# A change to a kernel

A Trainium2 kernel in raw Bass. Each change is traced through the code before it is run; then its result is given, and at the end why.

## The inputs

From the reference program:

~~~python
D_MODEL = 1024
BATCH = 1
SEQ = 128
DEPTH = 2
DEC_BATCH = 1
DEC_SEQ = 256
PAST_LEN = 128
GRID_W = 64
EPS = 1e-6
ATT_HEADS = 8
ATT_KV_HEADS = 2
HEAD_DIM = 64
ATT_GROUP = ATT_HEADS // ATT_KV_HEADS
ATT_W = ATT_HEADS * HEAD_DIM
KV_W = ATT_KV_HEADS * HEAD_DIM
ATT_COLS = ATT_W + 2 * KV_W
WINDOW = 128
BLK = 128
ROPE_BASE = 10000.0
RW_HEADS = 4
RW_HD = 64
RW_W = RW_HEADS * RW_HD
RW_W_RANK = 32
RW_A_RANK = 32
RW_G_RANK = 64
RW_COLS = 3 * RW_W + RW_W_RANK + RW_A_RANK + RW_G_RANK
RW_DECAY_SCALE = 0.606531
RW_GN_EPS = 64e-5
SSD_HEADS = 4
SSD_HD = 64
SSD_W = SSD_HEADS * SSD_HD
SSD_GROUPS = 2
SSD_STATE = 64
SSD_CONV_K = 3
SSD_CONV_DIM = SSD_W + 2 * SSD_GROUPS * SSD_STATE
SSD_CHUNK = 128
SSD_COLS = SSD_W + SSD_CONV_DIM + SSD_HEADS
IN_COLS = ATT_COLS + RW_COLS + SSD_COLS
MIX_W = ATT_W + RW_W + SSD_W
N_EXPERTS = 16
N_GROUPS = 4
EXP_PER_GROUP = N_EXPERTS // N_GROUPS
TOP_K = 2
D_FF = 256
MOE_BLK = 128
kernel_name = 'hybrid_diffusion_prefix_trunk_step'
~~~

The reference program's inputs, by name, type and shape:

~~~text
x_prompt: float32 [1, 128, 1024]
x_sample: float32 [1, 256, 1024]
cache_k: float32 [1, 2, 128, 2, 64]
cache_v: float32 [1, 2, 128, 2, 64]
state_rwkv: float32 [1, 2, 2, 4, 64, 64]
state_ssd: float32 [1, 2, 2, 4, 64, 64]
c: float32 [1, 1024]
c_ctx: float32 [1024]
w_mod: float32 [2, 1024, 6144]
b_mod: float32 [2, 6144]
norm1_w: float32 [2, 1024]
norm2_w: float32 [2, 1024]
w_in: float32 [2, 1024, 2436]
w_out: float32 [2, 1024, 1024]
q_norm_w: float32 [2, 64]
k_norm_w: float32 [2, 64]
attn_sink: float32 [2, 8]
rw_mu: float32 [2, 2, 896]
rw_w0: float32 [2, 2, 256]
rw_w_up: float32 [2, 2, 32, 256]
rw_a0: float32 [2, 2, 256]
rw_a_up: float32 [2, 2, 32, 256]
rw_g_up: float32 [2, 64, 256]
rw_k_k: float32 [2, 256]
rw_k_a: float32 [2, 256]
rw_r_k: float32 [2, 4, 64]
rw_ln_w: float32 [2, 256]
rw_ln_b: float32 [2, 256]
ssd_conv_w: float32 [2, 3, 512]
ssd_conv_b: float32 [2, 512]
ssd_dt_bias: float32 [2, 2, 4]
ssd_a_log: float32 [2, 2, 4]
ssd_d: float32 [2, 4]
ssd_norm_w: float32 [2, 256]
router_w: float32 [1024, 16]
router_bias: float32 [16]
exp_gate: float32 [2, 16, 1024, 256]
exp_up: float32 [2, 16, 1024, 256]
exp_down: float32 [2, 16, 256, 1024]
~~~

## The kernel

This version passes the check below. Parts that the changes do not touch are left out, as marked.

~~~python
import concourse.bass as bass
from concourse import mybir
from contextlib import ExitStack
DEPTH = 2
P = 128
D = 1024
KT = D // P
TILES = 3
COL = [0, P + 1, 2 * P + 1]
W = 3 * P + 1
LAT = COL[1]
TILE_COLUMNS = [(0, LAT), (LAT, COL[2]), (COL[2], W)]
# ... lines 13 to 29 left out
STORED = EXPERTS - HELD
# ... lines 31 to 51 left out
        for place in MOD_PLACES:
# ... lines 53 to 59 left out
    for at in [(m, x) for m in range(DEPTH) for x in MOD_PLACES]:
# ... lines 61 to 73 left out
RW_BATCHES = [(0, 0), (0, 1), (1, 0), (2, 1), (2, 0), (1, 1)]
# ... lines 75 to 110 left out
        for n, step in enumerate(RW_STEPS):
# ... lines 112 to 117 left out
    for step in recurrence(5):
# ... lines 119 to 127 left out
def columns(names):
    at, out = 0, {}
    for name, n in names:
        out[name] = (at, at + n)
        at += n
    return out, at
# ... lines 134 to 138 left out
CONST_COLS, CONST_N = columns([
# ... lines 140 to 143 left out
    ("head", 128), ("rot", 128), ("inv", 192), ("rw0", 128), ("rw1", 128), ("nd0", 64), ("nd1", 64),
# ... lines 145 to 158 left out
def psum_plan():
    plan = []
    def g(consumer, *key):
        plan.append((key, consumer))
    def fill(l, place):
        for step in modulation_steps(l, place):
            g("a" if step[0] == "mod" else "v", *step)
    for l in range(DEPTH):
# ... lines 167 to 197 left out
        for step, t in ATT_STEPS:
# ... lines 199 to 210 left out
        for step, b in RW_ORDER:
            if step == "products":
                for half in range(2):
                    g("v", "g4", l, b, half)
# ... lines 215 to 229 left out
            elif step[:5] == "cross":
                for m in (b, b + 1):
                    g("v", "cross", l, m, int(step[-1]))
            elif step == "merge0":
                g("v", "t", l, b, 5)
                g("a", "t", l, b + 1, 5)
                g("v", "tt", l, b, 0)
                g("a", "tt", l, b + 1, 0)
            elif step == "merge1":
                g("v", "tt", l, b, 1)
                g("a", "tt", l, b + 1, 1)
# ... lines 241 to 252 stand in the diff
            elif step == "output":
                for d in range(2):
                    g("v", "y", l, b, d)
                if b:
                    g("v", "yS", l, b)
            elif step == "fill":
# ... lines 259 to 286 left out
        for half in range(2):
# ... lines 288 to 327 left out
        for step, b in HELD_STEPS:
# ... lines 329 to 336 left out
        fill(l, "tail")
    return plan
def weight_stream(plan):
    out = []
    for key, _ in plan:
# ... lines 342 to 363 left out
def homes_of(stream, plan):
    order_of = {key: n for n, (key, _) in enumerate(plan)}
    last, number = [None] * len(HOMES), [0] * len(HOMES)
    home, before, count, early = [], [], [], set()
    was_lent = False
    for n, (where, _) in enumerate(stream):
        kind = where[0]
        wide = kind == "expert" and where[2] < EXPERTS
        key = stream[n][1]
        at = order_of[key[:3] + (0,) if key[0] == "out" else key]
# ... lines 374 to 405 left out
        last[i] = n
    loads = []
    for n, (where, _) in enumerate(stream):
        if n not in early:
            loads.append(n)
        after = []
# ... lines 412 to 422 left out
    for l in range(DEPTH):
        first = [n for n in loads if stream[n][0][:2] == ("expert", l) and
                 (HOMES[home[n]][0] in ("sq", "hT", "ring") if before[n] is None else stream[before[n]][0][0] == "fixed")]
        at = sorted(loads.index(n) for n in first)
# ... lines 427 to 430 left out
        at = loads.index(next(n for n in loads if stream[n][0] == ("expert", l, STORED, 0)))
        loads[at:at] = more
    assert sorted(loads) == list(range(len(stream)))
    return home, before, count, loads
def program(nc, a):
# ... lines 436 to 440 left out
    with ctx:
# ... lines 442 to 445 left out
        def shaped(ap, *dims):
            names = [f"d{i}" for i in range(len(dims))]
            sizes = {k: v for k, v in zip(names[1:], dims[1:])}
            return ap.rearrange(f"p ({' '.join(names)}) -> p {' '.join(names)}", **sizes)
# ... lines 450 to 490 left out
        def carve(base, *dims):
            n = 1
            for x in dims:
                n *= x
            assert base[1] + n <= base[2], (base, dims)
            ap = base[0][:, base[1]:base[1] + n]
            base[1] += n
            return shaped(ap, *dims) if len(dims) > 1 else ap
# ... lines 499 to 505 left out
        S = [[carve(rw, 4, 64) for _ in range(2)] for _ in range(2)]
# ... lines 507 to 522 left out
        diag = [carve(lent, 8, P) for _ in range(2)]
        att_cols = carve(lent, 3 * 64)
        v_tm = y_rw.rearrange("p k n -> p (k n)")[:, 0:TILES * P].rearrange("p (t n) -> p t n", t=TILES)
        tail = [u_flat, 0, 13 * (W + 2)]
        probsT = carve(tail, 3, 8, P)
        tail[1] = tail[2] - 4 * W
        assert tail[1] >= 3 * 8 * P
        conv = carve(tail, 4, W)
        rw2 = [arena, reuse, AREN]
        tail = [u_flat, 0, 13 * (W + 2)]
        spare = [tmp, 0, 2 * W]
        g4 = [carve(rw2, 4, 4, 64) for _ in RW_BATCHES]
# ... lines 535 to 537 left out
        dta = carve(lent, W)
        cs = carve(lent, W)
        lora_at = LAYER_COLS["lora"][0]
        dt_t = small[:, lora_at:lora_at + W]
        neg_a = small[:, lora_at + W:lora_at + W + 4]
        r_rhs = carve(spare, 4, 64)
# ... lines 544 to 551 stand in the diff
        ss = [ring, KEPT * ITEM, SLOTS * ITEM]
        le = carve(ss, 8, W)
        ce = carve(ss, 8, 2 * P)
        decay_in = carve(ss, 4, 4)
        chunk_decay = carve(ss, 2, 4)
        assert ss[1] <= step_start
# ... lines 558 to 575 left out
        hidT = [carve(mo, P) for _ in range(2)]
# ... lines 577 to 579 left out
        arena_homes = [carve(mo, ITEM) for _ in range(ARENA_HOMES)]
# ... lines 581 to 595 left out
        held = [carve(at_o, 512) for _ in range(HELD)]
# ... lines 597 to 606 left out
        def bc(ap, dim, n):
            ap = ap.unsqueeze(dim)
            shape = list(ap.shape)
            shape[dim] = n
            return ap.broadcast_to(shape)
# ... lines 612 to 614 left out
        index = {key: n for n, (key, _) in enumerate(plan)}
        read_no = {}
        count = {"a": 0, "v": 0}
        for key, consumer in plan:
            count[consumer] += 1
            read_no[key] = count[consumer]
        psum_filled = sem("psum_filled")
# ... lines 622 to 624 left out
        def open_bank(pe, *key):
            n = index[key]
            assert n == opened[0], (key, plan[opened[0]])
            opened[0] += 1
            if n >= 8:
                old, consumer = plan[n - 8]
                pe.wait_ge(psum_read[consumer], read_no[old])
            return banks[n % 8]
# ... lines 633 to 636 left out
        def filled(eng, *key):
            eng.wait_ge(psum_filled, index[key] + 1)
            return banks[index[key] % 8]
        def read(*key):
            consumer = plan[index[key]][1]
            released[consumer] += 1
            assert read_no[key] == released[consumer], key
            return psum_read[consumer]
        def taken(eng, *key):
            eng.wait_ge(psum_read[plan[index[key]][1]], read_no[key])
# ... lines 647 to 651 left out
        def reads_before(consumer, n):
            return sum(c == consumer for _, c in plan[:n])
# ... lines 654 to 722 left out
        more_xb_loaded = [[sem(f"xb_loaded_{l}_{b}") for b in range(EXPERTS, BLOCKS)] for l in range(DEPTH)]
        more_ready = [[sem(f"more_weights_ready_{l}_{i}") for i in range(2 * EXPERT_ITEMS)] for l in range(DEPTH)]
        share_ready = sem("share_ready")
        y_written = [sem(f"y_written{i}") for i in range(3)]
        more_y_written = [[sem(f"y_written_{l}_{b}") for b in range(EXPERTS, BLOCKS)] for l in range(DEPTH)]
# ... lines 728 to 751 left out
        def _(sp):
# ... lines 753 to 820 left out
        def _(pool):
            pool.wait_ge(norm_consts_loaded, 16)
            pool.wait_ge(consts_loaded, 16)
            pool.tensor_copy(counting[:, 0:P], C("before")).then_inc(counting_ready, 1)
# ... lines 825 to 827 left out
            pool.dma_start(x_slots.rearrange("(b p) c -> p b c", p=SLOT),
                           bc(o_flat[0:SLOT, 0:D], 1, BLOCKS)).then_inc(slots_cleared, 16)
            pool.dma_start(y_slots[STORED * SLOT:, :].rearrange("(b p) c -> p b c", p=SLOT),
                           bc(o_flat[0:SLOT, 0:D], 1, BLOCKS - STORED)).then_inc(slots_cleared, 16)
            for l in range(DEPTH):
# ... lines 833 to 835 left out
                for b in range(len(RW_BATCHES)):
                    pool.wait_ge(powers_ready, len(RW_BATCHES) * l + b - b % 2 + 2)
                    left = g4[b][:, :, 2, :]
                    pool.tensor_tensor(left, left, bc(C("ident64"), 1, 4), ALU.add).then_inc(cross_left_ready, 1)
# ... lines 840 to 894 left out
        HALVES = (slice(0, 64), slice(64, P))
        @block.tensor
        def _(pe):
# ... lines 898 to 908 left out
            def mm(out, lhsT, rhs, start=True, stop=True):
                return nc.tensor.matmul(out, lhsT, rhs, start=start, stop=stop, skip_group_check=True)
# ... lines 911 to 961 left out
            def in_projection(l):
                for c in range(U_TILES):
# ... lines 964 to 966 left out
                    if U_ORDER[c] == UDT:
                        at = (c % 2) * KT * P
                        for i in range(2):
                            for j in range(4):
                                k = 4 * i + j
                                last = mm(bank[32 * j:32 * j + 32, 0:W], item[:, at + k * DT_PLACE:at + (k + 1) * DT_PLACE],
# ... lines 973 to 983 left out
            def after_u(l, step):
                if step[:4] == "lora":
# ... lines 986 to 989 left out
                    banks_ = [open_bank(pe, name, l, *key) for name, key, _, _ in parts]
                    pe.wait_ge(lora_ready, l + 1)
                    for bank, (_, _, r0, r1) in zip(banks_, parts):
# ... lines 993 to 1031 left out
            def attention(l):
                def att_scores(t):
                    c0 = COL[t]
                    if t == 0:
                        banks_ = [open_bank(pe, "sc", l, 0, g) for g in range(2)]
                        pe.wait_ge(rope_ready, l + 1)
                        for m in range(4):
                            for g, side in enumerate(HALVES):
                                last = mm(banks_[g][:, m * P:(m + 1) * P], qn[side, m, 0:P], qn[side, 4, 0:P])
# ... lines 1041 to 1044 left out
                    for m in range(4):
                        banks_ = [open_bank(pe, "sc", l, t, 2 * m + g) for g in range(2)]
                        for swapped in ("", "_swapped"):
                            for g, side in enumerate(HALVES):
                                mm(banks_[g][:, band:band + P], C("ident" + swapped, side),
                                   C(f"ssd{2 - t}" + swapped, side), not swapped, False)
                        for g, side in enumerate(HALVES):
                            mm(banks_[g][:, 0:2 * P], qn[side, m, c0:c0 + P], qn[side, 4, LAT:W], False, False)
                        for g, side in enumerate(HALVES):
                            mm(banks_[g][:, 2 * P:3 * P], qn[side, m, c0:c0 + P], Lp("kc", side), False, True)\
                                .then_inc(psum_filled, 1)
                def att_values(t):
# ... lines 1057 to 1069 left out
                    for b in range(key_tiles(t)):
                        for g, side in enumerate(HALVES):
                            taken(pe, "pT", l, t, 1, b)
                            if t == 0:
                                v = v_tm[:, 0, side]
                            elif b < 2:
                                v = v_tm[:, 1 + b, side]
                            else:
                                v = Lp("vc")[:, side]
                            last = mm(bank[side, :], v, probsT[:, b, 4 * g:4 * g + 4, :], b == 0, b == key_tiles(t) - 1)
                    last.then_inc(psum_filled, 1)
                for step, t in ATT_STEPS:
                    if step == "scores":
                        att_scores(t)
                        if t != 1:
                            fill(l, f"sc{t}")
                    else:
# ... lines 1087 to 1105 stand in the diff
                    fill(l, b)
                elif step == "attended":
                    attended_output(l, b)
                elif step in RW_STEPS or step in ("products", "bases"):
                    inverse_step(l, step, b)
                elif step[:4] == "ssd_":
# ... lines 1112 to 1124 left out
            def ssd_step(l, step, k):
# ... lines 1126 to 1133 left out
                elif step == "ssd_rows":
                    banks_ = [open_bank(pe, "cs", l, 4 * d + k) for d in range(2)]
                    for d, bank in enumerate(banks_):
                        rows_ = slice(32 * d, 32 * d + 32)
                        pick = C("ident", rows_)[:, 32 * d + k:32 * d + k + 1].broadcast_to([32, P])
                        mm(bank[:, 0:W], pick, cs[rows_, :]).then_inc(psum_filled, 1)
# ... lines 1140 to 1145 left out
                elif step == "ssd_scores":
                    for g, p in enumerate(HALVES):
# ... lines 1148 to 1159 left out
            def products(l, b):
                t, d = RW_BATCHES[b]
                banks_ = [open_bank(pe, "g4", l, b, half) for half in range(2)]
                for i in range(2):
                    for k in range(2):
                        for c, q in enumerate(HALVES):
                            c0 = COL[t] + CHUNK * c
                            for half, p in enumerate(HALVES):
                                at = (2 * i + k) * P
                                last = mm(banks_[half][q, at:at + P], kb[p, k, d, i, c0:c0 + CHUNK],
# ... lines 1170 to 1172 left out
            def powers(l, b):
                t, d = RW_BATCHES[b]
                banks_ = [open_bank(pe, "nd", l, b, half) for half in range(2)]
                for i in range(2):
                    for c, q in enumerate(HALVES):
                        c0 = COL[t] + CHUNK * c
                        for half, p in enumerate(HALVES):
# ... lines 1180 to 1183 left out
            def inverse_step(l, step, b):
                pair = (b, b + 1)
# ... lines 1186 to 1190 left out
                elif step == "bases":
                    for m in pair:
                        powers(l, m)
                elif step[:5] == "power":
                    k = int(step[-1])
                    if k == 1:
                        pe.wait_ge(powers_ready, len(RW_BATCHES) * l + b + 2)
                    if k < 4:
                        banks_ = [open_bank(pe, "p", l, m, k) for m in pair[::-1]]
                        if k > 1:
                            taken(pe, "p", l, b, k - 1)
                        last = sixteen(banks_, 256, pw[::-1], pwT[::-1], (1, 0))
                        if k < 3:
                            last = sixteen(banks_, 0, pwT[::-1], pw[::-1], (1, 0))
                        for ins in last:
                            ins.then_inc(psum_filled, 1)
                    if k > 1:
                        banks_ = [open_bank(pe, "t", l, m, k) for m in pair]
                        if k == 2:
                            pe.wait_ge(matrices_ready, len(RW_BATCHES) * l + b + 2)
                        if k == 4:
                            for m in pair:
                                taken(pe, "p", l, m, 3)
                        else:
                            pe.wait_ge(powers_plus_one, len(RW_BATCHES) * l + b + k - 1)
                        if k > 2:
                            for m in pair:
                                taken(pe, "t", l, m, k - 1)
                        for ins in sixteen(banks_, 0, [pwT[0], pwT[1] if k == 4 else cross[1]], inv):
                            ins.then_inc(psum_filled, 1)
                elif step == "transpose":
                    banks_ = [open_bank(pe, "tT", l, m) for m in pair]
                    for m in pair:
                        taken(pe, "t", l, m, 4)
                    one = bc(C("ident64"), 1, 4)
                    for ins in sixteen(banks_, 0, inv, [one, one]):
                        ins.then_inc(psum_filled, 1)
                elif step[:5] == "cross":
                    k = int(step[-1])
                    banks_ = [open_bank(pe, "cross", l, m, k) for m in pair]
                    if k:
                        for m in pair:
# ... lines 1233 to 1239 stand in the diff
                    taken(pe, "cross", l, b + 1, 0)
                    taken(pe, "tT", l, b + 1)
# ... lines 1242 to 1255 stand in the diff
                    b = q
                    t, d = RW_BATCHES[b]
                    c0 = COL[t]
                    bank = open_bank(pe, "kbt", l, b)
                    for i in range(2):
                        for k in range(2):
                            at = (2 * i + k) * P
                            last = tr(bank[:, at:at + P], kb[:, k, d, i, c0:c0 + P])
                    last.then_inc(psum_filled, 1)
                    return
# ... lines 1266 to 1284 stand in the diff
                        pe.wait_ge(state_ready, l + 1)
                    else:
                        taken(pe, "st", l, q - 1, 1)
# ... lines 1288 to 1309 stand in the diff
                    for j in range(4):
                        for d, side in enumerate(sides):
# ... lines 1312 to 1318 stand in the diff
                            last = mm(banks_[d][p, i * 64:i * 64 + 64], kb_tm[slot_of(batches[d])][side, 2 * i + 1, p],
                                      x_sol[side, j, :], False, True)
                            if j == 3:
# ... lines 1322 to 1328 stand in the diff
                                i, p = j // 2, HALVES[j % 2]
                                lhsT = rv_tm[side, i, tiles[d], p] if left is None else left[side, j, :]
                                last = mm(banks_[d][p, i * 64:i * 64 + 64], lhsT, g4[batches[d]][side, j, k, :],
                                          k == 1 and i == 0, k == 3)
                                if k == 3 and j == 3:
                                    last.then_inc(psum_filled, 1)
                    if q:
                        bank = open_bank(pe, "yS", l, q)
                        for i in range(2):
                            for d in range(2):
                                for p in HALVES:
                                    at = (2 * d + i) * 64
                                    last = mm(bank[p, at:at + 64], old[p, 2 * d + i, :],
# ... lines 1342 to 1357 left out
            def ssd_output(l, t):
# ... lines 1359 to 1363 left out
                for d in range(2):
                    for g in range(2):
                        for hh, p in enumerate(HALVES):
# ... lines 1367 to 1372 left out
                for d in range(2):
                    src = shaped(Lp("sssd"), 4, 64) if t == 1 + d else h_mid
                    for g, hh in ((0, 0), (1, 1), (0, 1), (1, 0)):
                        q = HALVES[g]
                        last = mm(banks_[g][HALVES[hh], 0:P], src[q, 2 * d + hh, :],
# ... lines 1378 to 1380 left out
            def out_projection(l):
                items_ = {}
                def add_features(bank, n, half, features):
# ... lines 1384 to 1386 left out
                    for k in features:
                        at = off + (k - first) * P
                        last = mm(bank[:, lo:hi], items_[0 if n < OUT_AHEAD else n // 2][:, at:at + P], o[:, k, lo:hi],
# ... lines 1390 to 1424 left out
            def moe(l):
# ... lines 1426 to 1459 left out
                def gathered(pair):
                    for k in range(2):
                        bank = open_bank(pe, "xp", l, pair, k)
                        if k == 0:
                            pe.wait_ge(picks_ready, 2 * l + pair + 1)
# ... lines 1465 to 1607 left out
        def _(act):
            chain = [0]
            def link(ins):
                chain[0] += 1
                ins.then_inc(chain_a, 1)
                act.wait_ge(chain_a, chain[0])
            def f(out, in_, func, **kw):
                return nc.scalar.activation(out, in_, func, **kw)
# ... lines 1616 to 1627 left out
            def fill(l, place):
                for kind, ml, c in modulation_steps(l, place):
# ... lines 1630 to 1632 left out
                    f(mod_rows[c % 2][:, 0:P], bank[:, 0:P], ACT.Copy).then_inc(read("mod", ml, c), 1)
# ... lines 1634 to 1667 left out
            def in_projection(l):
                for c in range(U_TILES):
# ... lines 1670 to 1673 left out
                    if c % 2:
                        bank = filled(act, "u", l, c)
                        tile = U_ORDER[c]
                        f(u[:, tile, 1:W + 1], bank[:, 0:W], ACT.Copy).then_inc(read("u", l, c), 1)
# ... lines 1678 to 1689 left out
            def after_u(l, step):
                if step[:4] == "lora":
# ... lines 1692 to 1696 left out
                    if i < 2:
                        bank = filled(act, "gg", l, i)
                        f(gate_rw[:, i, :], bank[:, 0:W], ACT.Copy).then_inc(read("gg", l, i), 1)
# ... lines 1700 to 1705 left out
                elif step == "rw_values":
                    for i in range(2):
                        bank = filled(act, "rvt", l, i)
                        f(rv_tm[:, i, :, :], shaped(bank[:, 0:3 * P], 3, P), ACT.Copy).then_inc(read("rvt", l, i), 1)
# ... lines 1710 to 1718 left out
                elif step == "v_columns":
                    bank = filled(act, "vt", l)
                    f(v_tm, shaped(bank[:, 0:3 * P], 3, P), ACT.Copy).then_inc(read("vt", l), 1)
                elif step == "dt_sums":
                    bank = filled(act, "dts", l)
                    f(u[0:DT_ROWS, UDT, 1:W + 1], bank[0:DT_ROWS, 0:W], ACT.Copy).then_inc(read("dts", l), 1)
            def attention(l):
# ... lines 1726 to 1745 left out
                def copies(t):
                    for g in range(2):
                        for b in range(key_tiles(t)):
                            if plan[index["pT", l, t, g, b]][1] == "a":
                                bank = filled(act, "pT", l, t, g, b)
                                filled(act, "pv", l, t - 1)
                                f(probsT[:, b, 4 * g:4 * g + 4, :], shaped(bank[:, :], 4, P), ACT.Copy)\
                                    .then_inc(read("pT", l, t, g, b), 1)
                    bank = filled(act, "pv", l, t)
                    f(o[:, 0:4, COL[t]:COL[t] + P], shaped(bank[:, :], 4, P), ACT.Copy)\
# ... lines 1756 to 1792 left out
            def rwkv_step(l, step, b):
# ... lines 1794 to 1797 left out
                def copy(out, *key):
                    bank = filled(act, *key)
                    n = out.shape[1] * out.shape[2]
                    f(out, shaped(bank[:, 0:n], out.shape[1], out.shape[2]), ACT.Copy).then_inc(read(*key), 1)
                if step == "ssd_columns":
                    bank = filled(act, "dtt", l)
                    f(dtc, bank[:, 0:6 * DT_ROWS].rearrange("p (t k r) -> p t k r", t=TILES, k=2), ACT.Copy)\
                        .then_inc(read("dtt", l), 1)
                elif step == "ssd_rows":
                    for k in (b, 4 + b):
                        bank = filled(act, "cs", l, k)
                        f(le[:, k, :], bank[:, 0:W], ACT.Copy).then_inc(read("cs", l, k), 1)
# ... lines 1810 to 1812 left out
                elif step == "ssd_tokens":
                    bank = filled(act, "xt", l, b)
                    f(x_tm[:, b, :], bank[:, 0:3 * P], ACT.Copy).then_inc(read("xt", l, b), 1)
# ... lines 1816 to 1819 left out
                elif step[:5] == "power":
                    k = int(step[-1])
                    if k == 3:
                        filled(act, "t", l, b, 3)
                        bank = filled(act, "p", l, b, 3)
                        f(power[0][:, 1, :, :], shaped(bank[:, 256:512], 4, 64), ACT.Copy)\
                            .then_inc(read("p", l, b, 3), 1)
                    elif k < 3:
                        if k == 1:
                            act.wait_ge(matrices_ready, len(RW_BATCHES) * l + b + 2)
                        for m in (1, 0):
                            if k == 2 and m == 0:
                                filled(act, "t", l, b, 2)
                            elif k == 2:
                                act.wait_ge(powers_plus_one, len(RW_BATCHES) * l + b + 1)
                            copy(power[m].rearrange("p k j n -> p (k j) n"), "p", l, b + m, k)
                    if k > 1:
                        copy(inv[1], "t", l, b + 1, k)
                elif step == "transpose":
                    for m in (b, b + 1):
# ... lines 1840 to 1846 stand in the diff
                    if b >= 4:
# ... lines 1848 to 1856 stand in the diff
                bank = filled(act, "lgT", l)
                f(shaped(rt[:, 1, 0:32], 2, 16), shaped(bank[:, 0:64], 2, 32)[:, :, 0:16],
                  ACT.Sigmoid).then_inc(read("lgT", l), 1)
                for t in range(TILES):
                    for k in range(2):
                        bank = filled(act, "hm", l, t, k)
                        f(h_tm[:, t, 512 * k:512 * k + 512], bank[:, :], ACT.Copy).then_inc(read("hm", l, t, k), 1)
# ... lines 1864 to 1870 left out
                def copy_tokens(b):
                    bank = filled(act, "xb", l, b)
                    f(turned_at(b), shaped(bank[:, :], KT, SLOT), ACT.Copy).then_inc(read("xb", l, b), 1)
                def gathered(pair):
                    for k in range(2):
                        bank = filled(act, "xp", l, pair, k)
                        f(xbT[:, 2 * pair:2 * pair + 2, 4 * k:4 * k + 4, :].rearrange("p b c s -> p c b s"),
                          shaped(bank[:, :], 4, 2, SLOT), ACT.Copy).then_inc(read("xp", l, pair, k), 1)
# ... lines 1879 to 1886 left out
                for b in range(STORED):
# ... lines 1888 to 1897 left out
                    if b == 5:
                        for t in range(TILES):
                            bank = filled(act, "oh", l, t)
                            f(share[:, t, :, :], shaped(bank[:, :], HELD, P), ACT.Copy).then_inc(read("oh", l, t), 1)
# ... lines 1902 to 1915 left out
                for step, b in HELD_STEPS:
# ... lines 1917 to 1922 left out
                    elif step == "hT" and b in TURNED_BY_ACT:
                        bank = filled(act, "hT", l, b)
                        f(hidT[b % 2], bank[:, 0:P], ACT.Copy).then_inc(read("hT", l, b), 1)
# ... lines 1926 to 1948 left out
        def _(dve):
            v = nc.vector
            chain = [0]
            def link(ins):
                chain[0] += 1
                ins.then_inc(chain_v, 1)
                dve.wait_ge(chain_v, chain[0])
            def tt(out, x, y, op):
                return v.tensor_tensor(out, x, y, op)
# ... lines 1958 to 2162 left out
            def ssd_step(l, step, k):
# ... lines 2164 to 2171 left out
                elif step == "ssd_queries":
# ... lines 2173 to 2180 left out
                    q, r = HALVES[g], 4 * d + 2 * g
                    tt(ce[q, r:r + 2, :], ce[q, r:r + 2, :], bc(u[q, UC, 1 + LAT:1 + W], 1, 2), ALU.mult)
                elif step == "ssd_values":
                    taken(dve, "xt", l, k)
                    xv = x_tm[:, k, 0:2 * P].rearrange("p (h c) -> p h c", h=4)
                    for d in range(2):
                        tt(xdt[:, k, d, :, :], xv, bc(dtc[:, k, 0, 32 * d:32 * d + 4], 2, 64), ALU.mult)
                elif step == "ssd_scores":
# ... lines 2189 to 2194 left out
                    for g in range(2):
                        bank = filled(dve, "gt", l, k, g)
                        for r in (2 * g, 4 + 2 * g):
                            x = le[:, r:r + 2, COL[k]:COL[k] + P]
                            last = tt(x, x, bc(bank[:, 0:P], 1, 2), ALU.mult)
                        last.then_inc(read("gt", l, k, g), 1)
                elif step == "ssd_ends":
                    taken(dve, "gt", l, TILES - 1, 1)
                    for i, (t, d) in enumerate(SSD_STATES):
                        last = tt(xdd[:, i, :, :], xdt[:, t, d, :, :], bc(decay_in[:, i, :], 2, 64), ALU.mult)
                    last.then_inc(xdd_ready, 1)
                elif step == "ssd_states":
                    init = shaped(Lp("sssd"), 4, 64)
                    bank = filled(dve, "hst", l)
                    for i, (t, d) in enumerate(SSD_STATES):
# ... lines 2210 to 2212 left out
                        else:
                            for g, q in enumerate(HALVES):
# ... lines 2215 to 2219 left out
            def inverse_step(l, step, b):
                pair = (b, b + 1)
                one = bc(C("ident64"), 1, 4)
                def four(bank, at=0):
                    return shaped(bank[:, at:at + 256], 4, 64)
                if step == "products":
                    mask = bc(bc(C(f"rw{RW_BATCHES[b][1]}"), 1, 2), 1, 2)
                    for half in range(2):
                        bank = filled(dve, "g4", l, b, half)
                        tt(g4[b].rearrange("p j (a k) n -> p j a (k n)", k=2)[:, half::2, :, :],
                           shaped(bank[:, :], 2, 2, P), mask, ALU.mult)\
                            .then_inc(read("g4", l, b, half), 1)
                elif step == "bases":
# ... lines 2233 to 2235 left out
                    for s, m in enumerate(pair):
                        for half in range(2):
                            bank = filled(dve, "nd", l, m, half)
                            tt(power[s][:, 0, half::2, :], shaped(bank[:, 0:P], 2, 64),
                               bc(C(f"nd{RW_BATCHES[m][1]}"), 1, 2), ALU.mult).then_inc(read("nd", l, m, half), 1)
                    taken(dve, "g4", l, b + 1, 1)
                    for s, m in enumerate(pair):
                        tt(power[s][:, 1, :, :], g4[m][:, :, 2, :], bc(C("inv")[:, 0:64], 1, 4), ALU.mult)\
                            .then_inc(powers_ready, 1)
                    if b:
                        filled(dve, "cross", l, b - 1, 1)
                    taken(dve, "nd", l, b + 1, 1)
                    tt(inv[0], power[0][:, 0, :, :], one, ALU.add).then_inc(matrices_ready, 1)
                    for i, q in enumerate(HALVES):
                        last = tt(inv[1][HALVES[1 - i]], power[1][q, 0, :, :], bc(C("ident64", q), 1, 4), ALU.add)
                    last.then_inc(matrices_ready, 1)
                elif step[:5] == "power" and step != "power1":
                    k = int(step[-1])
                    if k < 4:
# ... lines 2255 to 2257 left out
                        tt(cross[1], power[1][:, 1, :, :], one, ALU.add).then_inc(powers_plus_one, 1)
                    if k == 3:
                        bank = filled(dve, "p", l, b + 1, 3)
                        dve.wait_ge(powers_plus_one, len(RW_BATCHES) * l + b + 2)
                        tt(power[1][:, 1, :, :], four(bank, 256), one, ALU.add).then_inc(read("p", l, b + 1, 3), 1)
                    bank = filled(dve, "t", l, b, k)
                    if k == 2:
                        dve.wait_ge(matrices_ready, len(RW_BATCHES) * l + b + 1)
                    else:
                        taken(dve, "t", l, b, k - 1)
                    tt(inv[0], inv[0], four(bank), ALU.add).then_inc(read("t", l, b, k), 1)
                elif step[:5] == "cross":
                    k = int(step[-1])
# ... lines 2271 to 2282 stand in the diff
            def recurrence_step(l, step, q):
# ... lines 2284 to 2294 stand in the diff
                            taken(dve, "st", l, q - 1, 1)
                        else:
                            dve.wait_ge(state_ready, l + 1)
                        for d in range(2):
                            k = slice(2 * d, 2 * d + 2)
                            last = tt(S_kept[:, k, :], old[:, k, :], bc(decay_step[:, k, chunk_of(q, d)], 2, 64), ALU.mult)
# ... lines 2301 to 2409 left out
            def routing(l):
# ... lines 2411 to 2428 left out
                def duels(out, x):
                    low, high, even, odd = x[:, :, 0:2], x[:, :, 2:4], x[:, :, 0::2], x[:, :, 1::2]
# ... lines 2431 to 2458 left out
                def pick(pair):
                    for e in (2 * pair, 2 * pair + 1):
                        for t in range(TILES):
                            at = 16 * t + e
# ... lines 2463 to 2469 left out
                tt(g3(19), shaped(bank[:, 0:48], TILES, 16), bc(first, 1, TILES), ALU.add).then_inc(read("pos", l), 1)
# ... lines 2471 to 2499 left out
            def moe(l):
# ... lines 2501 to 2504 left out
                def turned(b):
                    bank = filled(dve, "hT", l, b)
                    v.tensor_copy(hidT[b % 2], bank[:, 0:P]).then_inc(read("hT", l, b), 1)
# ... lines 2508 to 2812 left out
~~~

## The check

Each version is built for the chip and then run in the instruction-level simulator with its race detector on. The run must end, and the outputs must be finite and agree with the reference within bounds. A version can fail by a data race, a semaphore race, a deadlock, NaN or inf, wrong values, a read of memory that it has not written, or a refusal by the build. The simulator fills memory that was never written with NaN and refuses most reads of bytes that still belong to an earlier tile.

## Change 1, to the kernel above

~~~diff
--- before.py
+++ after.py
@@ -241,12 +241,14 @@
             elif step == "factors":
                 g("a", "kbt", l, b)
             elif step == "values":
-                g("a", "rv", l, b)
+                for odd in range(2):
+                    g("a", "rv", l, b, odd)
             elif step == "carry":
                 for half in range(2):
                     g("v", "rS", l, b, half)
             elif step == "solve":
-                g("a", "x", l, b)
+                for odd in range(2):
+                    g("av"[odd], "x", l, b, odd)
             elif step == "state":
                 for d in range(2):
                     g("v", "st", l, b, d)
@@ -544,8 +546,10 @@
         power = [carve(tail, 2, 4, 64) for _ in range(2)]
         x_sol = carve(tail, 4, 64)
         inv = [carve(tail, 4, 64) for _ in range(2)]
-        invT = [carve(tail, 4, 64) for _ in RW_BATCHES]
-        cross = [carve(spare, 4, 64) for _ in range(2)]
+        invT_all = carve(tail, len(RW_BATCHES), 4, 64)
+        invT = [invT_all[:, b, :, :] for b in range(len(RW_BATCHES))]
+        cross_all = carve(spare, 2, 4, 64)
+        cross = [cross_all[:, m, :, :] for m in range(2)]
         r_values = [carve(tail, 4, 64) for _ in range(CHUNKS)]
         ar = shaped(hT_flat, 2, 2, 2, W)
         kb = shaped(sq_flat, 2, 2, 2, W)
@@ -1087,19 +1091,23 @@
                         att_values(t)
                         if t:
                             fill(l, f"pv{t}")
-            def sixteen(banks_, at, lhsT, rhs, turned=(0, 1)):
+            def sixteen(banks_, at, lhsT, rhs, turned=(0, 1), place=lambda m, j: j):
                 for j in range(4):
                     last = []
                     for m in range(2):
                         for i, q in enumerate(HALVES):
                             out = HALVES[(i + turned[m]) % 2]
-                            ins = mm(banks_[m][out, at + 64 * j:at + 64 * j + 64], lhsT[m][q, j, :], rhs[m][q, j, :])
+                            ins = mm(banks_[m][out, at + 64 * j:at + 64 * j + 64], lhsT[m][q, place(m, j), :], rhs[m][q, j, :])
                         last.append(ins)
                 return last
-            def eight(bank, at, lhsT, rhs):
+            def sixteen_by(turned, banks_, lhsT, rhs):
+                last = [None, None]
                 for j in range(4):
-                    for q in HALVES:
-                        last = mm(bank[q, at + 64 * j:at + 64 * j + 64], lhsT[q, j, :], rhs[q, j, :])
+                    for m in range(2):
+                        for i, q in enumerate(HALVES):
+                            k = turned(m, j)
+                            at = 64 * (2 * m + j // 2)
+                            last[k] = mm(banks_[k][HALVES[(i + k) % 2], at:at + 64], lhsT[m][q, j, :], rhs[m][q, j, :])
                 return last
             def rwkv_step(l, step, b):
                 if step == "fill":
@@ -1233,7 +1241,8 @@
                             taken(pe, "t", l, m, 5)
                     else:
                         pe.wait_ge(cross_left_ready, len(RW_BATCHES) * l + b + 2)
-                    for ins in sixteen(banks_, 0, [g4[m][:, :, 2, :] for m in pair], inv):
+                    left = [g4[m][:, :, 2, :] for m in pair]
+                    for ins in sixteen_by(lambda m, j: (m + j) % 2, banks_, left, inv) if k else sixteen(banks_, 0, left, inv):
                         ins.then_inc(psum_filled, 1)
                 elif step == "merge0":
                     banks_ = [open_bank(pe, "t", l, m, 5) for m in pair]
@@ -1242,14 +1251,14 @@
                     for ins in sixteen(banks_, 0, [invT[m] for m in pair], cross):
                         ins.then_inc(psum_filled, 1)
                     banks_ = [open_bank(pe, "tt", l, m, 0) for m in pair]
-                    for m in range(2):
-                        eight(banks_[m], 0, cross[m], invT[pair[m]]).then_inc(psum_filled, 1)
+                    for ins in sixteen_by(lambda m, j: j % 2, banks_, cross, [invT[m] for m in pair]):
+                        ins.then_inc(psum_filled, 1)
                 elif step == "merge1":
                     banks_ = [open_bank(pe, "tt", l, m, 1) for m in pair]
                     taken(pe, "cross", l, b + 1, 1)
                     for m in pair:
                         taken(pe, "tt", l, m, 0)
-                    for ins in sixteen(banks_, 0, cross, [invT[m] for m in pair]):
+                    for ins in sixteen(banks_, 0, cross, [invT[m] for m in pair], place=lambda m, j: j ^ m):
                         ins.then_inc(psum_filled, 1)
             def recurrence_step(l, step, q):
                 if step == "factors":
@@ -1266,19 +1275,22 @@
                 chain, old = int(q >= CONTEXT_STEPS), S[int(q >= CONTEXT_STEPS)][q % 2]
                 chunks = [chunk_of(q, d) for d in range(2)]
                 sides = [HALVES[c % 2] for c in chunks]
+                turned = lambda d, j: HALVES[(chunks[d] + j) % 2]
                 starts = [COL[c // 2] + CHUNK * (c % 2) for c in chunks]
                 tiles = [c // 2 for c in chunks]
                 batches = [batch_of(q, d) for d in range(2)]
                 if step == "values":
-                    bank = open_bank(pe, "rv", l, q)
+                    banks_ = [open_bank(pe, "rv", l, q, odd) for odd in range(2)]
                     for d in range(2):
                         taken(pe, "g4", l, batches[d], 1)
                     for j in range(4):
                         for d, side in enumerate(sides):
                             p = HALVES[j % 2]
-                            last = mm(bank[side, 64 * j:64 * j + 64], g4[batches[d]][side, j, 0, :],
+                            at = 64 * (j // 2)
+                            last = mm(banks_[j % 2][turned(d, j), at:at + 64], g4[batches[d]][side, j, 0, :],
                                       rv_tm[side, j // 2, tiles[d], p])
-                    last.then_inc(psum_filled, 1)
+                            if j >= 2 and d:
+                                last.then_inc(psum_filled, 1)
                 elif step == "carry":
                     banks_ = [open_bank(pe, "rS", l, q, half) for half in range(2)]
                     if q == CONTEXT_STEPS:
@@ -1288,22 +1300,24 @@
                     for i in range(2):
                         for d, side in enumerate(sides):
                             for half, p in enumerate(HALVES):
-                                last = mm(banks_[half][side, i * 64:i * 64 + 64],
+                                last = mm(banks_[half][turned(d, half), i * 64:i * 64 + 64],
                                           ar[p, d, i, 0, starts[d]:starts[d] + CHUNK], old[p, 2 * d + i, :])
                                 if i and d:
                                     last.then_inc(psum_filled, 1)
                 elif step == "solve":
-                    bank = open_bank(pe, "x", l, q)
+                    banks_ = [open_bank(pe, "x", l, q, odd) for odd in range(2)]
                     for d in range(2):
                         taken(pe, "tt", l, batches[d], 1)
-                    taken(pe, "rv", l, q)
+                    taken(pe, "rv", l, q, 1)
                     if q:
                         taken(pe, "rS", l, q, 1)
                     rhs = r_rhs if q else r_values[0]
                     for j in range(4):
                         for d, side in enumerate(sides):
-                            last = mm(bank[side, 64 * j:64 * j + 64], invT[batches[d]][side, j, :], rhs[side, j, :])
-                    last.then_inc(psum_filled, 1)
+                            rows_, at = turned(d, j), 64 * (j // 2)
+                            last = mm(banks_[j % 2][side, at:at + 64], invT[batches[d]][rows_, j, :], rhs[rows_, j, :])
+                            if j >= 2 and d:
+                                last.then_inc(psum_filled, 1)
                 elif step == "state":
                     banks_ = [open_bank(pe, "st", l, q, d) for d in range(2)]
                     taken(pe, "kbt", l, batches[1])
@@ -1312,7 +1326,8 @@
                             i, p = j // 2, HALVES[j % 2]
                             mm(banks_[d][p, i * 64:i * 64 + 64], kb_tm[slot_of(batches[d])][side, 2 * i, p],
                                rv_tm[side, i, tiles[d], p], i == 0, False)
-                    taken(pe, "x", l, q)
+                    for odd in range(2):
+                        taken(pe, "x", l, q, odd)
                     for j in range(4):
                         for d, side in enumerate(sides):
                             i, p = j // 2, HALVES[j % 2]
@@ -1322,7 +1337,8 @@
                                 last.then_inc(psum_filled, 1)
                 elif step == "output":
                     banks_ = [open_bank(pe, "y", l, q, d) for d in range(2)]
-                    taken(pe, "x", l, q)
+                    for odd in range(2):
+                        taken(pe, "x", l, q, odd)
                     for k, left in ((1, None), (3, x_sol)):
                         for j in range(4):
                             for d, side in enumerate(sides):
@@ -1840,7 +1856,8 @@
                         copy(invT[m], "tT", l, m)
                 elif step == "merge0":
                     copy(inv[1], "t", l, b + 1, 5)
-                    copy(invT[b + 1], "tt", l, b + 1, 0)
+                    bank = filled(act, "tt", l, b + 1, 0)
+                    f(invT_all[:, b:b + 2, 1::2, :], shaped(bank[:, 0:256], 2, 2, 64), ACT.Copy).then_inc(read("tt", l, b + 1, 0), 1)
                 elif step == "merge1":
                     copy(invT[b + 1], "tt", l, b + 1, 1)
                 elif step == "factors":
@@ -1848,9 +1865,10 @@
                         filled(act, "st", l, b - 3, 1)
                     copy(kb_tm[slot_of(b)], "kbt", l, b)
                 elif step == "values":
-                    copy(r_values[b], "rv", l, b)
+                    for odd in range(2):
+                        copy(r_values[b][:, odd::2, :], "rv", l, b, odd)
                 elif step == "solve":
-                    copy(x_sol, "x", l, b)
+                    copy(x_sol[:, 0::2, :], "x", l, b, 0)
             def moe(l):
                 bank = filled(act, "lg", l, 1)
                 f(rt[:, 1, 32:48], bank[:, 0:EXPERTS], ACT.Sigmoid).then_inc(read("lg", l, 1), 1)
@@ -2271,12 +2289,16 @@
                     mask = C("inv")[:, 64 * (1 + k):64 * (2 + k)]
                     for m in range(2):
                         bank = filled(dve, "cross", l, b + m, k)
-                        tt(cross[m], four(bank), bc(mask, 1, 4), ALU.mult).then_inc(read("cross", l, b + m, k), 1)
+                        if k:
+                            tt(cross_all[:, :, m::2, :], shaped(bank[:, 0:256], 2, 2, 64), bc(bc(mask, 1, 2), 1, 2), ALU.mult)\
+                                .then_inc(read("cross", l, b + m, k), 1)
+                        else:
+                            tt(cross[m], four(bank), bc(mask, 1, 4), ALU.mult).then_inc(read("cross", l, b + m, k), 1)
                 elif step == "merge0":
                     bank = filled(dve, "t", l, b, 5)
                     v.tensor_copy(inv[0], four(bank)).then_inc(read("t", l, b, 5), 1)
                     bank = filled(dve, "tt", l, b, 0)
-                    v.tensor_copy(invT[b], four(bank)).then_inc(read("tt", l, b, 0), 1)
+                    v.tensor_copy(invT_all[:, b:b + 2, 0::2, :], shaped(bank[:, 0:256], 2, 2, 64)).then_inc(read("tt", l, b, 0), 1)
                 elif step == "merge1":
                     bank = filled(dve, "tt", l, b, 1)
                     v.tensor_copy(invT[b], four(bank)).then_inc(read("tt", l, b, 1), 1)
@@ -2284,11 +2306,14 @@
                 chain, final = int(q >= CONTEXT_STEPS), q == CONTEXT_STEPS - 1
                 old, new = S[chain][q % 2], S[chain][1 - q % 2]
                 if step == "carry":
-                    taken(dve, "rv", l, q)
+                    taken(dve, "rv", l, q, 1)
                     for half in range(2):
                         bank = filled(dve, "rS", l, q, half)
                         tt(r_rhs[:, half::2, :], shaped(bank[:, 0:P], 2, 64), r_values[q][:, half::2, :], ALU.add)\
                             .then_inc(read("rS", l, q, half), 1)
+                elif step == "solve":
+                    bank = filled(dve, "x", l, q, 1)
+                    v.tensor_copy(x_sol[:, 1::2, :], shaped(bank[:, 0:P], 2, 64)).then_inc(read("x", l, q, 1), 1)
                 elif step == "state":
                     if q:
                         if q > CONTEXT_STEPS or q == 1:
~~~

### Trace

1. The hunks, in order.
 - `psum_plan`: "rv" gains an `odd` index, with both banks read by ACT. "x" gains one too, with odd 0 read by ACT and odd 1 by DVE.
 - Buffers: `invT_all` and `cross_all` replace separate carves of the same total size. `invT` and `cross` become views of them.
 - `sixteen` gains `place` on its lhsT index. `eight` is removed and `sixteen_by` added.
 - PE "cross": `k` = 1 uses `sixteen_by` with `(m + j) % 2`.
 - PE "merge0": tt banks use `sixteen_by` with `j % 2`. "merge1" uses `place` = `j ^ m`.
 - PE recurrence: values, carry and solve use `turned` halves and two banks. "state" and "output" take both x banks.
 - ACT: tt 0 goes to odd j of `invT_all`; rv is copied in two halves; x is copied for even j.
 - DVE: cross 1 goes to `cross_all`; tt 0 goes to even j; there is a new "solve" copy of odd j.

2. Plan and buffers. Both "rv" keys and both "x" keys are opened in PE order odd 0, odd 1, which matches the plan loops. Sizes: `carve(tail, 6, 4, 64)` is 1536 columns, the same as six carves of 256; `carve(spare, 2, 4, 64)` is 512 as before. Space is unchanged.

3. Which tile writes which bank in `sixteen_by`? Bank `k` always gets `HALVES[(i + k) % 2]` from rows `HALVES[i]`. Bank 0 is thus diagonal and bank 1 anti-diagonal, so each bank × quadrant is fed by a single row tile. The Trainium skill's PSUM page makes TensorE writes from different row tiles into one bank × quadrant the hazard, and this layout avoids it.

4. Data layout after "merge0". Before it, pair member 1 has swapped halves in both `cross[1]` and `invT[b+1]`, since `sixteen` turns member 1. The tt result is turned again when j is odd, so it is swapped exactly when m + j is odd. Slot `64 * (2 * m + j // 2)` in bank j % 2 is read as `shaped(bank[:, 0:256], 2, 2, 64)` into `invT_all[:, b:b + 2, 0::2, :]` by DVE, and into `1::2` by ACT. The indices agree.

5. Does DVE overwrite `invT` while PE still reads it in tt 0? Bank 0's last matmul is j = 2, m = 1; after it only j = 3 remains, which reads odd j. DVE writes `0::2`. The "t" matmuls that also read `invT` were issued earlier, and the TensorE page states that matmuls complete in program order. No overlap.

6. The order of increments for tt 0. With `k = j % 2`, `last[0]` is j = 2, m = 1, i = 1, and `last[1]` is j = 3, m = 1, i = 1. Bank 0's increment comes first, in agreement with `filled`, which waits for `index[key] + 1` on one shared count.

7. Layout in "cross" with k = 1. Here bank `(m + j) % 2` holds slot `2m + j // 2`. Bank 0 has m = 0 with j = 0, 2 and m = 1 with j = 1, 3. DVE stores it at `cross_all[:, :, 0::2, :]`, so for m = 1 true j = 1 lands at place 0 and j = 3 at place 2. "merge1" reads `place(m, j) = j ^ m`, which undoes that. The halves are swapped when m + j is odd, as in `invT`. The values are consistent.

8. Does the increment order also hold for this use? PE opens `banks_` as ("cross", l, b, 1), then ("cross", l, b+1, 1). Let their indices be n and n + 1; `open_bank` asserts this order. The loop runs j outside, m inside:
 - j = 2: m = 0 gives k = 0; m = 1 gives k = 1.
 - j = 3: m = 0 gives k = 1; m = 1 gives k = 0.
 So `last[1]` is (j = 3, m = 0, i = 1), while `last[0]` is (j = 3, m = 1, i = 1), two matmuls later. Both get `ins.then_inc(psum_filled, 1)`. The loop that attaches the increments visits `last[0]` first, but an increment fires when its own instruction completes.

9. Following the count: before these two, `psum_filled` is n. The matmul of bank 1 raises it to n + 1. DVE runs `bank = filled(dve, "cross", l, b + m, k)` with m = 0, that is `psum_filled >= n + 1`, and passes. It then reads `bank[:, 0:256]` of bank 0. Still unfinished may be (j = 3, m = 1, i = 0 and 1), both written to `banks_[0]` at columns 64 * (2 + 1) = 192 to 255, in both halves. Those columns are inside DVE's read.

10. Is there another wait that closes this? The DVE "cross" branch as printed has only `k = int(step[-1])`, the mask and the loop with `filled`. No wait for n + 2 stands before the first `tt`; that one comes with m = 1, after the read of bank 0. Program order on PE says nothing about matmuls after the signalled one. In the old `sixteen`, m = 0 ended before m = 1 at j = 3, so the counts agreed. The finding: a PE write and a DVE read of one bank and quadrants, unordered, for every pair b and both layers.

11. "values": bank j % 2; j = 2, d = 1 ends bank 0 and j = 3, d = 1 ends bank 1, matching `if j >= 2 and d`. Even j keeps its half and odd j is turned; ACT copies 2 × 64 columns into `r_values[b][:, odd::2, :]`. Order and shapes agree.

12. "carry" and "solve": in carry, bank `half` takes only rows `HALVES[half]` and output `turned(d, half)`, matching turned odd j in `r_values`. In solve, `invT` and `rhs` are both read at `turned(d, j)` and written at `side`; after "merge1" both pair members are swapped exactly for odd j, so these agree. Bank 0 ends at j = 2, bank 1 at j = 3.

13. The new DVE copy writes `x_sol[:, 1::2, :]` after `filled(dve, "x", l, q, 1)`. Earlier PE readers of `x_sol` precede that fill in PE order, and "state" and "output" take both x keys. The dispatch lines that call DVE's `recurrence_step` for "solve" are left out.

14. Weighing: layout, bank tiles and the other counts hold. The k = 1 cross step has its two increments in the reverse of plan order, and nothing printed orders DVE's read of bank 0 after its last two matmuls. This does not depend on a schedule for a detector that follows semaphores, and it precedes any wrong values. The forecast is a data race on the PSUM bank of ("cross", l, b, 1).

Verdict before the run: it fails with a data race (chance of passing: 6 in 100).

### Result

The version failed with a data race.

~~~text
PsumBankConflict: PSUM bank conflict (core 0): DVE READ(bank1) and the earlier PE WRITE(bank1) both use PSUM bank 1, partitions 0-31, and nothing orders them: the earlier instruction is PE instruction #934 and engine DVE is only synchronized with PE instructions through #933.
Prior Instruction I-2909 :  PE Matmult out=[dt.float32@bank1_set+192:[[512, 64], [1, 64]]] in=[dt.float32@sb_u_set+1728:[[7740, 64], [1, 64]], dt.float32@sb_arena_set+7120:[[14390, 64], [1, 64]]] start_tensor_calc=True stop_tensor_calc=True tile_size=(64, 64) tile_position=(0, 0) 
Current Instruction I-12216 : DVE TensorTensor wait:S[psum_filled]>=146 out=[dt.float32@sb_tmp_set+256:[[770, 128], [128, 4], [1, 64]]] in=[dt.float32@bank1_set:[[512, 128], [1, 256]], dt.float32@sb_consts_set+1522:[[3956, 128], [0, 2], [0, 2], [1, 64]]] op=AluOpType.mult  update:S[psum_read_by_vector]++1
~~~

## Trying a fix

Steps 8 and 9 found this: `psum_filled>=146` is met at PE #933, while #934 still writes bank 1 at column 192 and the DVE multiply reads columns 0 to 255. A repair must end bank 0 first; `sixteen_by` can order `m` by bank.

~~~diff
--- before.py
+++ after.py
@@ -1104,5 +1104,5 @@
                 last = [None, None]
                 for j in range(4):
-                    for m in range(2):
+                    for m in sorted(range(2), key=lambda m: turned(m, j)):
                         for i, q in enumerate(HALVES):
                             k = turned(m, j)
~~~

At j = 3 the cross step now runs m = 1 into bank 0, then m = 0 into bank 1, so each increment follows all writes of its bank in plan order. For "merge0" both keys are equal and the stable sort keeps 0, 1. Slots, halves, counts and space stay as they were. The remaining risk is a fault that this early one hid, in the recurrence or in left-out lines; the printed layouts and waits there agree. Chance of passing: 90 in 100.

The patched version passed the check.

The pass confirms that this reordering of the matmuls removes the conflict in the simulator, and that no hidden fault shows there; the patched version was not run on a chip. The patch cures the fault: bank 0's two late matmuls now precede the increment that DVE's wait counts. It adds no wait, keeps every hunk of the change and gives up nothing visible in the printed lines. Ending bank 0 first is not the only repair, though the try says "must": a DVE wait for n + 2 before the read of bank 0 would order it as well. "merge0" keeps its order.

## Why change 1 failed

`psum_filled` is one shared count, and `filled` waits for `index[key] + 1`, so the increment that raises the count to `index[key] + 1` must come after the last write of that key's bank. With each increment on its bank's last matmul, as here, the banks must end in plan order. This comes from the code. Before the change `sixteen` tied bank `m` to pair member `m`, so at j = 3 bank 0 ended first.

The Trainium skill's PSUM page makes a TensorE write and a VectorE read of one bank and quadrant at once a `PSUM_COLLISION` with wrong data, so a chip is exposed whenever the two overlap (not run).

The trace in hindsight. The forecast was right. Steps 8 to 10 decided it, and they hold: "Both get `ins.then_inc(psum_filled, 1)`", yet the bank visited second by that loop is signalled first. Step 13 rests on a left-out dispatch line, and says so. The patched version leaves the layout of steps 4, 7, 11 and 12 as it was, so its pass supports those steps in the simulator: the outputs, with the swapped halves and `j ^ m` in use, agree within bounds.

To carry over. When a helper picks the bank from the loop indices and one shared count signals all banks, list which bank's last matmul is issued first, and compare that with the plan order that the readers' waits assume.
